# Layer with SSD mixer, pooling branch and top-4 of 32 experts

A Trainium2 kernel in raw Bass, and a series of changes to it. Each change is traced through the code, then its result is given.

The kernel runs one layer over 512 tokens: an SSD mixer in four groups, a pooling branch, a residual and norm, routing to 4 of 32 experts, and a closing gated block with a final norm. Each engine has its own queue, and counted semaphores order every hand-over; the tiles of projections and transposes are numbered by `PROJ` and `TRAN` and alternate between two PSUM banks each. In the expert part Vector builds slots of 128 rows per expert, Pool gathers rows into `xg` and scatters `y_sb`, Tensor multiplies, Scalar evacuates, and Sync streams the weights through `ring`. One pass over the 32 experts always runs, and `passes` repeats it under a branch while the largest row count exceeds `j * P`. Several semaphores start with a credit, such as 1 on `y_evac` and `y_free`, so that the first round of each loop can begin.

## The inputs

The reference program's inputs, by name, type and shape:

~~~text
x: float32 [1, 512, 1024]
p: float32 [1, 1, 512, 256]
mix_norm_g: float32 [1, 1024]
w_in: float32 [1, 1024, 8224]
conv_w: float32 [1, 4, 3072]
conv_b: float32 [1, 3072]
dt_bias: float32 [1, 32]
a_log: float32 [1, 32]
d_skip: float32 [1, 32]
ssd_norm_g: float32 [1, 2048]
w_ssd_out: float32 [1, 2048, 1024]
pool_w: float32 [1, 4, 256, 256]
pool_scale: float32 [1, 1024]
w_mix_out: float32 [1, 1024, 1024]
ffn_norm_g: float32 [1, 1024]
w_router: float32 [1, 1024, 32]
b_router: float32 [1, 32]
w_gate_up: float32 [1, 32, 1024, 2048]
b_gate_up: float32 [1, 32, 2048]
w_down: float32 [1, 32, 1024, 1024]
b_down: float32 [1, 32, 1024]
ple_norm_g: float32 [1, 1024]
w_ple_gate: float32 [1, 1024, 1024]
w_ple_proj: float32 [1, 256, 1024]
final_norm_g: float32 [1024]
~~~

## The kernel

This version passes the check below. Parts that the changes do not touch are left out, as marked.

~~~python
import numpy as np
from contextlib import ExitStack
import concourse.bass as bass
from concourse import mybir
F32 = mybir.dt.float32
BF16 = mybir.dt.bfloat16
I32 = mybir.dt.int32
U32 = mybir.dt.uint32
ACT = mybir.ActivationFunctionType
ALU = mybir.AluOpType
AX = mybir.AxisListType
P = 128
SEQ = 512
CH = SEQ // P
DM = 1024
KD = DM // P
DI = 2048
GR = 4
HG = 8
HEADS = GR * HG
HD = 64
GW = HG * HD
TAPS = 4
CT = 24
EPS = 1e-6
NE = 32
TOPK = 4
PASSES = SEQ // P
CHUNKS = 12
ROWS = SEQ * TOPK
LIMIT, ALPHA = 7.0, 1.702
# ... lines 32 to 38 left out
DPLE = 256
BIG = 1.0e30
class Link:
    def __init__(self, eng, sem):
        self.eng, self.sem, self.n, self.base = eng, sem, 0, 0
    def __call__(self, ins):
        self.n += 1
        ins.then_inc(self.sem, 1)
        self.eng.wait_ge(self.sem, self.base + self.n)
def projection_order():
    order = [("dt",)]
# ... lines 50 to 55 left out
    for q in range(4):
        order += [(k, q, i) for k in ("GS", "GP", "PO", "SO") for i in range(2)]
    order += [("MO", c, h) for c in range(CH) for h in range(2)]
    order += [("PP", c, h) for c in range(CH) for h in range(2)]
    return order
def fillers(g, c):
    if g + 1 < GR:
        n = g + 1
        return ([("X", n, 0), ("X", n, 1), ("X", n, 2)], [("X", n, 3), ("B", n), ("C", n)],
                [("Z", n, 0), ("Z", n, 1)], [("Z", n, 2), ("Z", n, 3)])[c]
    return [("U", c, 0), ("U", c, 1)]
def transpose_order():
    order = [("par",)] + [("h", c, h) for c in range(CH) for h in range(2)]
    for g in range(GR):
        order += [("xs", g, c) for c in range(CH)] + [("bt", g)]
        if g:
            order += [("y", g - 1, c) for c in range(CH)]
    order += [("y", GR - 1, c) for c in range(CH)]
    order += [("h2", c, h) for c in range(CH) for h in range(2)]
    order += [("p", c) for c in range(CH)]
    return order
PROJ = {k: i for i, k in enumerate(projection_order())}
TRAN = {k: i for i, k in enumerate(transpose_order())}
CONV = [k for k in projection_order() if k[0] in "XBC"]
CONVN = {k: i for i, k in enumerate(CONV)}
def weight_order():
    order = [(k + str(g), s) for g in range(GR) for k, s in (("X", 0), ("BC", 1), ("Z", 2))]
    order += [("U0", 0), ("U1", 2), ("PW", 1)]
    for q in range(4):
        order += [(f"G{q}", 0), (f"SO{q}", 2)]
    return order + [("M0", 0), ("M1", 2), ("PJ", 1)]
LAST_TILE = {f"X{g}": ("X", g, 3) for g in range(GR)} | {f"BC{g}": ("C", g) for g in range(GR)}
LAST_TILE |= {f"Z{g}": ("Z", g, 3) for g in range(GR)}
LAST_TILE |= {"U0": ("U", 1, 1), "U1": ("U", 3, 1), "PW": ("PO", 3, 1)}
LAST_TILE |= {f"G{q}": ("GP", q, 1) for q in range(4)} | {f"SO{q}": ("SO", q, 1) for q in range(4)}
LAST_TILE |= {"M0": ("MO", 3, 1), "M1": ("MO", 3, 1), "PJ": ("PP", 3, 1)}
LOADS = weight_order()
SLOT = dict(LOADS)
DMAS = {k: 2 if k[0] in "BG" else 4 if k == "PW" else 1 for k, _ in LOADS}
LOAD_COUNT = {k: 16 * sum(DMAS[j] for j, t in LOADS[:i + 1] if t == s) for i, (k, s) in enumerate(LOADS)}
PASS_T = 2 + 4 * NE
def program(nc, x, p, mix_norm_g, w_in, conv_w, conv_b, dt_bias, a_log, d_skip, ssd_norm_g,
# ... lines 98 to 101 left out
    with ctx:
        top = [-(-nc.sbuf_base // 64) * 64]
        def here(name, shape, dt):
            off = top[0]
            top[0] = -(-(off + int(np.prod(shape[1:])) * mybir.dt.size(dt)) // 64) * 64
            assert top[0] <= nc.sbuf_usable_end, name
            return nc.alloc_sbuf_tensor_at(name, shape, dt, offset=off)
        def sem(name):
            return ctx.enter_context(nc.semaphore(name))
# ... lines 111 to 131 left out
        wr = here("wr", [P, KD, NE], F32)
        pp_off = top[0]
        pp = here("pp", [P, CH, DM], F32)
        arena = top[0]
        top[0] = pp_off
        w_slot = [here("w_slot0", [P, 2 * KD * 256], F32), None, None]
        w_slot[1] = here("w_slot1", [P, KD * 256], F32)
        w_slot[2] = here("w_slot2", [P, 2 * KD * 256], F32)
        yT_off = top[0]
        xn = here("xn", [P, CH, DM], F32)
        top[0] = yT_off
        yT = here("yT", [P, DI // P, SEQ], F32)
        after_yT = top[0]
        top[0] = yT_off
        h2 = here("h2", [P, CH, DM], F32)
        fgain = here("fgain", [P, DM], F32)
        prow = here("prow", [P, CH, DPLE], F32)
        pT = here("pT", [P, 2, SEQ], F32)
        junk2 = here("junk2", [P, DM], F32)
        assert top[0] <= after_yT
        top[0] = after_yT
        hT = here("hT", [P, KD, SEQ], F32)
        x_off = top[0]
        xsT = here("xsT", [P, 4, SEQ], F32)
        xs_tok = here("xs_tok", [P, CH, GW], F32)
        top[0] = x_off
        X = here("X", [P, CH, DM], F32)
        bT = [here(f"bT{i}", [P, SEQ], F32) for i in range(2)]
        cT = [here(f"cT{i}", [P, SEQ], F32) for i in range(2)]
        b_tok = here("b_tok", [P, CH, P], F32)
        zs_off = top[0]
        zs = [here(f"zs{i}", [P, CH, GW], F32) for i in range(2)]
        top[0] = zs_off
        mT = here("mT", [P, KD, SEQ], F32)
        arow_off = top[0]
        arow = [here(f"arow{i}", [P, HG, P], F32) for i in range(2)]
        top[0] = arow_off
        gsig = [here(f"gsig{i}", [P, SEQ], F32) for i in range(4)]
        seg = [here(f"seg{i}", [P, HG, P], F32) for i in range(2)]
# ... lines 171 to 175 left out
        acc = [here(f"acc{i}", [P, SEQ], F32) for i in range(2)]
        pooled_off = top[0]
        pooled = here("pooled", [P, KD, SEQ], F32)
        top[0] = pooled_off
        braw = here("braw", [3 * NE, 3 * DM], F32)
        praw1 = here("praw1", [P, P], F32)
        praw2 = here("praw2", [32, P], F32)
        top[0] = pooled_off + KD * SEQ * 4
        win = [here(f"win{i}", [P, 16 + SEQ], F32) for i in range(3)]
        invc = here("invc", [P, 16], F32)
        dtb = here("dtb", [P, HEADS], F32)
        aexp = here("aexp", [P, HEADS], F32)
        dsk = here("dsk", [P, HEADS], F32)
        wdt = here("wdt", [P, KD, HEADS], F32)
        acum = here("acum", [P, CH, HEADS], F32)
        eacum = here("eacum", [P, CH, HEADS], F32)
        dstate = here("dstate", [P, CH, HEADS], F32)
        cdecay = here("cdecay", [P, CH, HEADS], F32)
        dta = here("dta", [P, CH, HEADS], F32)
        dt_v = [here(f"dt_v{i}", [P, CH, HEADS], F32) for i in range(6)]
        dtt = dt_v[0]
        acumT = here("acumT", [HEADS, SEQ], F32)
        junk_y = here("junk_y", [P, GW], F32)
        yss = here("yss", [P, 4 * GR], F32)
        yrs = here("yrs", [P, 4 * GR], F32)
        top[0] = arena
        ring = [here(f"ring{i}", [P, 2 * DM], F32) for i in range(CHUNKS)]
        xg = here("xg", [P, DM], F32)
        xgT = here("xgT", [P, KD, P], F32)
        gate_sb = here("gate_sb", [P, 512], F32)
        up_sb = here("up_sb", [P, 512], F32)
        sig_sb = here("sig_sb", [P, 512], F32)
        act_sb = here("act_sb", [P, 2, 512], F32)
        actT = here("actT", [P, KD, P], F32)
        y_sb = here("y_sb", [P, DM], F32)
        onehot = [here(f"onehot{i}", [P, CH, P], BF16) for i in range(2)]
        icur = here("icur", [P, 1], I32)
        dcur = here("dcur", [P, 1], I32)
        wpg = [here(f"wpg{i}", [P, KD, 512], F32) for i in range(2)]
        lg = here("lg", [P, CH, NE], F32)
        mx8 = here("mx8", [P, CH, 8], F32)
        ix8 = here("ix8", [P, CH, 8], U32)
        ixf = here("ixf", [P, CH, TOPK], F32)
        oh = here("oh", [P, CH, TOPK, NE], F32)
        chosen = here("chosen", [P, CH, NE], F32)
        slotv = here("slotv", [P, NE, 4], F32)
        rt = [here(f"rt{i}", [P, CH * NE], F32) for i in range(2)]
        cmax = here("cmax", [P, 1], F32)
        top[0] = arena
        yr = [here(f"yr{i}", [P, TOPK, DM], F32) for i in range(2)]
        x2 = [here(f"x2_{i}", [P, DM], F32) for i in range(2)]
        h3 = here("h3", [P, DM], F32)
        h3T = here("h3T", [P, KD, P], F32)
        ogain = here("ogain", [P, DM], F32)
        gt = here("gt", [P, DM], F32)
        junk3 = here("junk3", [P, DM], F32)
        o_sb = [here(f"o_sb{i}", [P, DM], F32) for i in range(2)]
        bank = [ctx.enter_context(nc.psum_tensor(f"bank{i}", [P, 512], F32)) for i in range(8)]
        pbank, tbank = bank[0:2], bank[2:4]
        cb_ps, yd_ps, yo_ps, st_ps = bank[4:8]
        lg_ps, rk_ps, cn_ps = bank[4], bank[5], bank[6]
        gu_ps, et_ps, dn_ps, sl_ps = bank[0:4], bank[4:6], bank[6:8], bank[7]
        acum_rows = nc.dram_tensor("acum_rows", [HEADS, SEQ], F32, kind="Internal").ap()
        x1_rows = nc.dram_tensor("x1_rows", [SEQ, DM], F32, kind="Internal").ap()
        h_rows = nc.dram_tensor("h_rows", [SEQ, DM], F32, kind="Internal").ap()
        y_rows = nc.dram_tensor("y_rows", [ROWS + P, DM], F32, kind="Internal").ap()
        x_v = x[0].rearrange("(c p) d -> p c d", p=P)
        out_v = out[0].rearrange("(c p) d -> p c d", p=P)
        win_v = w_in[0].rearrange("(k p) f -> p k f", p=P)
# ... lines 245 to 248 left out
        x_loaded = [sem(f"x_loaded{c}") for c in range(CH)]
        par_loaded, bias_loaded, gain_loaded = sem("par_loaded"), sem("bias_loaded"), sem("gain_loaded")
        dtw_loaded, p_loaded, x_again = sem("dtw_loaded"), sem("p_loaded"), sem("x_again")
        w_loaded = [sem(f"w_loaded{i}") for i in range(3)]
# ... lines 253 to 263 left out
        acc_init, silu_done = sem("acc_init"), sem("silu_done")
        seg_done, mask_done, decay_done = sem("seg_done"), sem("mask_done"), sem("decay_done")
        cb_done, m_done, xd_done = sem("cb_done"), sem("m_done"), sem("xd_done")
        yd_done, st_done, yo_done = sem("yd_done"), sem("st_done"), sem("yo_done")
        state_done, y_done, y_squares = sem("state_done"), sem("y_done"), sem("y_squares")
        y_ms, y_sqrt, yn_done = sem("y_ms"), sem("y_sqrt"), sem("yn_done")
        win_sum, pooled_done = sem("win_sum"), sem("pooled_done")
        merged = sem("merged")
        x1_squares, x1_sqrt, h2_done = sem("x1_squares"), sem("x1_sqrt"), sem("h2_done")
        rows_stored = sem("rows_stored")
        logits_mm, chosen_done, rank_mm = sem("logits_mm"), sem("chosen_done"), sem("rank_mm")
        slot_step = sem("slot_step")
        route_in, route_exp, route_done = sem("route_in"), sem("route_exp"), sem("route_done")
        onehot_done, onehot_used, slots_done = sem("onehot_done"), sem("onehot_used"), sem("slots_done")
        e_loaded = [sem(f"e_loaded{i}") for i in range(CHUNKS)]
        chunk_used, xg_loaded = sem("chunk_used"), sem("xg_loaded")
        et_done, et_free, gu_read = sem("et_done"), sem("et_free"), sem("gu_read")
        sig_done, act_done, y_evac, y_stored = sem("sig_done"), sem("act_done"), sem("y_evac"), sem("y_stored")
        idx_done = sem("idx_done")
        y_free = sem("y_free")
        passed = {e.engine: sem(f"passed_{n}") for e, n in ((nc.gpsimd, "pool"), (nc.tensor, "pe"), (nc.vector, "dve"))}
        moe_dve, moe_end = sem("moe_dve"), sem("moe_end")
        pg_loaded = sem("pg_loaded")
        yr_loaded = [sem("yr_loaded0"), sem("yr_loaded1")]
        x2_done, x3_done, f_squares, f_ms, f_sqrt, h3_done = sem("x2_done"), sem("x3_done"), sem("f_squares"), sem("f_ms"), sem("f_sqrt"), sem("h3_done")
        ft_done, ft_free, pg_done, pg_read, o_done = sem("ft_done"), sem("ft_free"), sem("pg_done"), sem("pg_read"), sem("o_done")
        ogain_loaded = sem("ogain_loaded")
        out_stored = [sem("out_stored0"), sem("out_stored1")]
        block = ctx.enter_context(nc.Block())
        def wait_proj(eng, key):
            eng.wait_ge(proj_done, PROJ[key] + 1)
        def free_proj(ins, key):
            return ins.then_inc(pfree[PROJ[key] % 2], 1)
        def wait_proj_read(eng, key):
            eng.wait_ge(pfree[PROJ[key] % 2], PROJ[key] // 2 + 1)
        def wait_tran(eng, key):
            eng.wait_ge(tran_done, TRAN[key] + 1)
        def free_tran(ins, key):
            return ins.then_inc(tfree[TRAN[key] % 2], 1)
        def wait_tran_read(eng, key):
            eng.wait_ge(tfree[TRAN[key] % 2], TRAN[key] // 2 + 1)
        def pb(key):
            return pbank[PROJ[key] % 2]
        def tb(key):
            return tbank[TRAN[key] % 2]
        def alone(eng):
            eng.sem_inc(passed[eng.engine], 1)
        def conv_dst(key):
            g = key[1]
            return {"X": lambda: xsT[:, key[2], :], "B": lambda: bT[g % 2][:, :],
                    "C": lambda: cT[g % 2][:, :]}[key[0]]()
        def conv_tile(key):
            g = key[1]
            return {"X": 4 * g + (key[2] if len(key) > 2 else 0), "B": 16 + g, "C": 20 + g}[key[0]]
        def passes(eng):
            with eng.Fori(1, PASSES) as j:
                rows = eng.value_load(maxcount[0:1, 0:1], min_val=0, max_val=SEQ)
                with eng.If(rows > j * P):
                    yield j
                eng.nop()
        @block.sync
        def _(sp):
            for c in range(CH):
                sp.dma_start(X[:, c, :], x_v[:, c, :]).then_inc(x_loaded[c], 16)
            sp.dma_start(wdt[:, :, :], win_v[:, :, DT0:DT0 + HEADS]).then_inc(dtw_loaded, 16)
            def load(k, s):
                full = w_slot[s][:, :]
# ... lines 331 to 382 left out
            with sp.Fori(0, NE) as e:
                expert_weights(e, e)
            sp.wait_ge(route_done, 1)
            for j in passes(sp):
                with sp.Fori(0, NE) as e:
                    expert_weights(j * NE + e, e)
            sp.wait_ge(moe_end, 1)
            sp.dma_start(ogain[:, :], final_norm_g.partition_broadcast(P)).then_inc(ogain_loaded, 16)
            for c in range(CH):
                if c >= 2:
# ... lines 393 to 400 left out
            for i in range(2):
                sp.wait_ge(out_stored[i], 16 * CH // 2)
        @block.gpsimd
        def _(pool):
            g = nc.gpsimd
            step = Link(pool, pool_step)
            for m, v in ((ident, 0.0), (upper, 1.0), (strict, 1.0), (ones, 1.0), (sel, 0.0),
# ... lines 408 to 424 left out
            for c in range(CH):
                iot(tokv[:, c, :, 0], [[0, NE]], base=0, channel_multiplier=1)
                iot(tokv[:, c, :, 1], [[0, NE]], base=P * c, channel_multiplier=0)
            pool.sem_inc(consts_done, 1)
            pool.wait_ge(bias_loaded, 16 * 6)
            for rows in (3 * NE, 2 * NE, NE):
# ... lines 431 to 433 left out
            def row_load(s):
                gg, c = divmod(s, CH)
                if s >= 2:
                    pool.wait_ge(seg_done, s - 1)
                pool.dma_start(arow[s % 2][:, :, :],
                               acum_rows[gg * HG:gg * HG + HG, c * P:c * P + P].partition_broadcast(P)
                               ).then_inc(arow_loaded[s % 2], 16)
# ... lines 441 to 465 left out
                    for i in range(2):
                        t = 2 * c + i
                        wait_proj_read(pool, ("U", c, i))
                        src, k = 0, 1
                        for n in range(c + 1):
                            dst = 1 + n % 2
                            o = g.tensor_tensor(win[dst][:, 16:], win[src][:, 16:], win[src][:, 16 - k:16 + SEQ - k],
                                                ALU.add)
                            if n < c:
                                step(o)
                            src, k = dst, 2 * k
                        o.then_inc(win_sum, 1)
            pool.wait_ge(y_done, GR * CH)
            pool.dma_start(X[:, :, :], x_v).then_inc(x_again, 16)
            wait_proj(pool, ("SO", 3, 1))
            pool.dma_start(fgain[:, :], ffn_norm_g[0].partition_broadcast(P)).then_inc(gain_loaded, 16)
            pool.dma_start(prow[:, :, :], p[0, 0].rearrange("(c p) d -> p c d", p=P)).then_inc(p_loaded, 16)
            def gather(m, col, steps):
                if not (isinstance(m, int) and m == 0):
                    pool.wait_ge(xg_loaded, 16 * m)
                    alone(pool)
                g.tensor_copy(icur[:, :], col).then_inc(idx_done, 1)
                pool.wait_ge(idx_done, steps)
                alone(pool)
                g.indirect_dma_start(out=xg[:, :], out_offset=None, in_=h_rows,
                                     in_offset=bass.IndirectOffsetOnAxis(ap=icur[:, 0:1], axis=0)
                                     ).then_inc(xg_loaded, 16)
            def scatter(n, col, steps):
                pool.wait_ge(y_evac, n + 2)
                alone(pool)
                g.tensor_copy(dcur[:, :], col).then_inc(idx_done, 1)
                pool.wait_ge(idx_done, steps)
                alone(pool)
                g.indirect_dma_start(out=y_rows, out_offset=bass.IndirectOffsetOnAxis(ap=dcur[:, 0:1], axis=0),
                                     in_=y_sb[:, :], in_offset=None).then_inc(y_stored, 16)
                pool.wait_ge(y_stored, 16 * n + 16)
                pool.sem_inc(y_free, 1)
            def one_pass(j):
                m0, k0 = j * (NE + 1), j * (2 * NE + 1)
                pool.wait_ge(slots_done, j + 1)
                gather(m0, tok_idx[:, 0:1], k0 + 1)
                with pool.Fori(0, NE) as e:
                    pool.wait_ge(et_done, j * PASS_T + 2 + e * 4)
                    gather(m0 + e + 1, tok_idx[:, bass.ds(e + 1, 1)], k0 + 2 + e * 2)
                    scatter(j * NE + e, dst_idx[:, bass.ds(e, 1)], k0 + 3 + e * 2)
            pool.sem_inc(y_free, 1)
            pool.wait_ge(rows_stored, 16 * 2 * CH)
            one_pass(0)
            pool.wait_ge(route_done, 1)
            for j in passes(pool):
                pool.wait_ge(et_done, j * PASS_T)
                one_pass(j)
            pool.wait_ge(y_stored, 16 * NE)
            pool.sem_inc(moe_end, 1)
        @block.scalar
        def _(act):
            a = nc.scalar
# ... lines 523 to 549 left out
            def silu(key):
                wait_proj_read(act, key)
                a.activation(conv_dst(key), acc[CONVN[key] % 2][:, :], ACT.Silu).then_inc(silu_done, 1)
# ... lines 553 to 588 left out
            def squares(s):
                gg, c = divmod(s, CH)
                act.wait_ge(y_done, s + 1)
                if s:
                    act.wait_ge(y_squares, s)
                a.activation(junk_y[:, :], zs[gg % 2][:, c, :], ACT.Square,
                             accum_out=yss[:, s:s + 1]).then_inc(y_squares, 1)
            def y_root(gg):
                act.wait_ge(y_ms, gg + 1)
                a.activation(yrs[:, 4 * gg:4 * gg + 4], yrs[:, 4 * gg:4 * gg + 4], ACT.Sqrt).then_inc(y_sqrt, 1)
# ... lines 599 to 624 left out
            for c in range(CH):
                wait_proj_read(act, ("MO", c, 1))
                a.activation(junk2[:, :], X[:, c, :], ACT.Square, accum_out=ss[:, c:c + 1]).then_inc(x1_squares, 1)
                act.wait_ge(x1_squares, c + 1)
# ... lines 629 to 652 left out
            def evacuate(u, b, dst):
                act.wait_ge(et_done, u + 1)
                a.activation(dst, et_ps[b][:, :].rearrange("p (k t) -> p k t", k=4), ACT.Copy).then_inc(et_free, 1)
            def sigmoid(n, h):
                act.wait_ge(gu_read, 2 * n + h + 3)
                a.activation(sig_sb[:, :], gate_sb[:, :], ACT.Sigmoid, scale=ALPHA).then_inc(sig_done, 1)
            def one_pass(j):
                u0, n0 = j * PASS_T, j * NE
                for h in range(2):
                    evacuate(u0 + h, h, xgT[:, 4 * h:4 * h + 4, :])
                with act.Fori(0, NE) as e:
                    n, u = n0 + e, u0 + 2 + e * 4
                    sigmoid(n, 0)
                    evacuate(u, 0, actT[:, 0:4, :])
                    sigmoid(n, 1)
                    for h in range(2):
                        evacuate(u + 1 + h, 1 - h, xgT[:, 4 * h:4 * h + 4, :])
                    evacuate(u + 3, 1, actT[:, 4:8, :])
                    act.wait_ge(chunk_used, n * CHUNKS + 2 * CHUNKS)
                    act.wait_ge(y_free, n + 1)
                    a.activation(y_sb[:, 0:512], dn_ps[0][:, :], ACT.Copy)
                    a.activation(y_sb[:, 512:], dn_ps[1][:, :], ACT.Copy).then_inc(y_evac, 1)
            act.sem_inc(y_evac, 1)
            one_pass(0)
            act.wait_ge(route_done, 1)
            for j in passes(act):
                one_pass(j)
            act.wait_ge(moe_end, 1)
            for c in range(CH):
# ... lines 682 to 691 left out
                a.activation(rstd[:, c:c + 1], rstd[:, c:c + 1], ACT.Sqrt).then_inc(f_sqrt, 1)
        @block.vector
        def _(dve):
            v = nc.vector
            step = Link(dve, dve_step)
            def mean_eps(dst, src, n):
                return v.tensor_scalar(dst, src, 1.0 / n, EPS, ALU.mult, ALU.add)
# ... lines 699 to 707 left out
            def scaled(key, dst, gains):
                wait_tran(dve, key)
                free_tran(v.tensor_tensor(dst, tb(key)[:, :].rearrange("p (k t) -> p k t", k=4),
                                          gains.unsqueeze(2).to_broadcast([P, 4, P]), ALU.mult), key)
# ... lines 712 to 734 left out
            def convolve(key):
                n, a = conv_tile(key), acc[CONVN[key] % 2]
                dve.wait_ge(acc_init, CONVN[key] + 1)
                for back in (1, 2, 3):
                    tap = 8 + (TAPS - 1 - back) * CT + n
                    o = v.scalar_tensor_tensor(a[:, back:], pb(key)[:, 0:SEQ - back], par1[:, tap:tap + 1],
                                               a[:, back:], ALU.mult, ALU.add)
                    if back < 3:
                        step(o)
                free_proj(o, key)
            def pool_mean(key):
                c, i = key[1:]
                m, width, s = 2 * c + i, 2 ** (c + 1), win[1 + c % 2]
                dve.wait_ge(win_sum, m + 1)
                step(v.scalar_tensor_tensor(pooled[:, m, :], s[:, 16:], 1.0 / width, win[0][:, 16:],
                                            ALU.mult, ALU.subtract))
                step(v.tensor_tensor(pooled[:, m, 0:width], s[:, 16:16 + width], invc[:, 0:width], ALU.mult))
                v.tensor_tensor(pooled[:, m, 0:width], pooled[:, m, 0:width], win[0][:, 16:16 + width],
                                ALU.subtract).then_inc(pooled_done, 1)
            def y_norm(gg):
                dve.wait_ge(y_squares, 4 * gg + 4)
                r = yrs[:, 4 * gg:4 * gg + 4]
                mean_eps(r, yss[:, 4 * gg:4 * gg + 4], GW).then_inc(y_ms, 1)
                dve.wait_ge(y_sqrt, gg + 1)
                step(v.reciprocal(r, r))
                for c in range(CH):
                    z = zs[gg % 2][:, c, :]
                    v.tensor_scalar(z, z, yrs[:, 4 * gg + c:4 * gg + c + 1], None, ALU.mult).then_inc(yn_done, 1)
            def y_out(gg):
                for c in range(CH):
                    scaled(("y", gg, c), yT[:, 4 * gg:4 * gg + 4, c * P:c * P + P], par2[:, 8 + 4 * gg:12 + 4 * gg])
# ... lines 766 to 815 left out
            for q in range(4):
                for i in range(2):
# ... lines 818 to 820 left out
                    wait_proj_read(dve, ("GP", q, i))
                    free_proj(v.scalar_tensor_tensor(mT[:, m, :], pb(key)[:, :], par2[:, m:m + 1],
                                                     gsig[2 + i][:, :], ALU.mult, ALU.mult), key)
                for i in range(2):
# ... lines 825 to 830 left out
                    wait_proj_read(dve, ("PO", q, i))
                    v.tensor_tensor(mT[:, m, :], mT[:, m, :], acc[0][:, :], ALU.add).then_inc(merged, 1)
                    dve.wait_ge(merged, m + 1)
            dve.wait_ge(x_again, 16)
            dve.wait_ge(gain_loaded, 16)
            for c in range(CH):
                for h in range(2):
                    key = ("MO", c, h)
                    xx = X[:, c, h * 512:h * 512 + 512]
                    wait_proj(dve, key)
# ... lines 841 to 845 left out
                step(v.reciprocal(r, r))
                wait_proj_read(dve, ("MO", c, 1))
                v.scalar_tensor_tensor(h2[:, c, :], X[:, c, :], r, fgain[:, :], ALU.mult, ALU.mult
                                       ).then_inc(h2_done, 1)
# ... lines 850 to 875 left out
            step(v.tensor_reduce(cmax[:, :], cn_ps[:, 0:NE], AX.X, ALU.max))
            v.tensor_copy(maxcount[:, :], cmax[:, :]).then_inc(route_done, 1)
            dve.wait_ge(route_exp, 1)
            step(v.tensor_reduce(rt[1][:, 0:CH], wx, AX.X, ALU.add))
            step(v.reciprocal(rt[1][:, 0:CH], rt[1][:, 0:CH]))
            step(v.tensor_tensor(wts[:], wx, rt[1][:, 0:CH].unsqueeze(2).to_broadcast([P, CH, TOPK]), ALU.mult))
            def slots(j, base):
                link = Link(dve, slot_step)
                link.base = base
                with dve.Fori(0, NE // 2) as e:
                    for i in range(2):
                        n = j * NE + e * 2 + i
                        dve.wait_ge(onehot_used, n + 1)
                        v.tensor_tensor(onehot[i][:], slotrow[:, :].unsqueeze(1).to_broadcast([P, CH, P]),
                                        rankm[:, :, bass.ds(e * 2 + i, 1)].to_broadcast([P, CH, P]),
                                        ALU.is_equal).then_inc(onehot_done, 1)
                dve.wait_ge(onehot_used, j * NE + NE + 2)
                link(v.tensor_copy(slotv[:], sl_ps[:, 0:4 * NE].rearrange("p (e f) -> p e f", f=4)))
                tok, full = rt[0][:, 0:NE], rt[1][:, 0:NE]
                link(v.tensor_tensor(tok, slotv[:, :, 0], slotv[:, :, 1], ALU.add))
                link(v.tensor_copy(tok_idx[:, 0:NE], tok))
                link(v.scalar_tensor_tensor(tok, tok, float(TOPK), slotv[:, :, 2], ALU.mult, ALU.add))
                link(v.tensor_scalar(full, slotv[:, :, 3], -1.0, 1.0, ALU.mult, ALU.add))
                v.scalar_tensor_tensor(dst_idx[:, :], full, slotdump[:, 0:1], tok, ALU.mult, ALU.add
                                       ).then_inc(slots_done, 1)
                return link.n
            def activate(n, h, link):
                dve.wait_ge(chunk_used, n * CHUNKS + CHUNKS + 4 * h + 4)
                link(v.tensor_scalar(gate_sb[:, :], gu_ps[2 * h][:, :], LIMIT, None, ALU.min))
                v.tensor_scalar(up_sb[:, :], gu_ps[2 * h + 1][:, :], LIMIT, -LIMIT, ALU.min, ALU.max
                                ).then_inc(gu_read, 1)
                dve.wait_ge(gu_read, 2 * n + h + 3)
                link(v.scalar_tensor_tensor(up_sb[:, :], up_sb[:, :], 1.0, gate_sb[:, :], ALU.add, ALU.mult))
                dve.wait_ge(sig_done, 2 * n + h + 1)
                v.tensor_tensor(act_sb[:, h, :], up_sb[:, :], sig_sb[:, :], ALU.mult).then_inc(act_done, 1)
            def one_pass(j):
                with dve.Fori(0, NE) as e:
                    n = j * NE + e
                    link = Link(dve, moe_dve)
                    link.base = n * 4
                    activate(n, 0, link)
                    activate(n, 1, link)
            dve.sem_inc(gu_read, 2)
            per_slots = slots(0, 0)
            one_pass(0)
            for j in passes(dve):
                dve.wait_ge(y_free, j * NE + 1)
                v.tensor_scalar(rankm[:], rankm[:], float(-P), None, ALU.add).then_inc(slot_step, 1)
                dve.wait_ge(slot_step, j * (per_slots + 1))
                alone(dve)
                slots(j, j * (per_slots + 1))
                one_pass(j)
            dve.wait_ge(moe_end, 1)
            dve.wait_ge(ogain_loaded, 16)
            def root(c, k):
                r = rstd[:, c:c + 1]
                dve.wait_ge(f_squares, k)
                mean_eps(r, ss[:, c:c + 1], DM).then_inc(f_ms, 1)
                dve.wait_ge(f_sqrt, k)
                step(v.reciprocal(r, r))
                return r
            for c in range(CH):
                xx = x2[c % 2][:, :]
                dve.wait_ge(yr_loaded[c % 2], 32 * (c // 2 + 1))
                for k in range(TOPK):
                    o = v.scalar_tensor_tensor(xx, yr[c % 2][:, k, :], wts[:, c, k:k + 1], xx, ALU.mult, ALU.add)
                    if k < TOPK - 1:
                        step(o)
                o.then_inc(x2_done, 1)
                r = root(c, 2 * c + 1)
                v.tensor_scalar(h3[:, :], xx, r, None, ALU.mult).then_inc(h3_done, 1)
                for h in range(2):
                    dve.wait_ge(ft_done, 2 * c + h + 1)
                    v.tensor_tensor(h3T[:, 4 * h:4 * h + 4, :], et_ps[h][:, :].rearrange("p (k t) -> p k t", k=4),
# ... lines 950 to 957 left out
                v.scalar_tensor_tensor(o_sb[c % 2][:, :], xx, r, ogain[:, :], ALU.mult, ALU.mult).then_inc(o_done, 1)
        @block.tensor
        def _(pe):
            t = nc.tensor
            def tile(key, parts):
                i = PROJ[key]
                if i >= 2:
                    pe.wait_ge(pfree[i % 2], i // 2)
                for n, (a, b) in enumerate(parts):
                    o = t.matmul(pb(key)[:, :], a, b, start=n == 0, stop=n == len(parts) - 1)
                o.then_inc(proj_done, 1)
            def loaded(k, per=1):
                pe.wait_ge(w_loaded[SLOT[k]], LOAD_COUNT[k])
            def turned(key, blocks):
                i = TRAN[key]
                if i >= 2:
                    pe.wait_ge(tfree[i % 2], i // 2)
                for n, b in enumerate(blocks):
                    r, w = b.shape
                    o = t.transpose(tb(key)[0:w, n * P:n * P + r], b, ident[0:r, 0:r])
                o.then_inc(tran_done, 1)
# ... lines 979 to 993 left out
            o.then_inc(proj_done, 1)
            w512 = lambda s: w_slot[s][:, :].rearrange("p (k f) -> p k f", k=KD)
            def project(key):
                kind, a = key[0], key[1]
                if kind == "X":
                    loaded(f"X{a}")
                    tile(key, [(w512(0)[:, k, key[2] * P:key[2] * P + P], hT[:, k, :]) for k in range(KD)])
                elif kind in "BC":
                    loaded(f"BC{a}")
                    off = 0 if kind == "B" else P
                    tile(key, [(w512(1)[:, k, off:off + P], hT[:, k, :]) for k in range(KD)])
                elif kind == "Z":
                    loaded(f"Z{a}")
                    c = key[2]
                    tile(key, [(hT[:, k, c * P:c * P + P], w512(2)[:, k, :]) for k in range(KD)])
                elif kind == "U":
                    m = 2 * a + key[2]
                    loaded(f"U{m // 4}")
                    w = w512(2 * (m // 4))
                    tile(key, [(w[:, k, m % 4 * P:m % 4 * P + P], hT[:, k, :]) for k in range(KD)])
                else:
                    loaded(f"G{a}")
                    off = (0 if kind == "GS" else 256) + key[2] * P
                    tile(key, [(w512(0)[:, k, off:off + P], hT[:, k, :]) for k in range(KD)])
            order = projection_order()
            for key in order[1:11]:
# ... lines 1020 to 1062 left out
            for q in range(4):
                for kind in ("GS", "GP"):
                    for i in range(2):
                        project((kind, q, i))
                if q == 0:
                    for cc in range(CH):
                        pe.wait_ge(yn_done, 4 * (GR - 1) + 1 + cc)
                        turned(("y", GR - 1, cc), [zs[(GR - 1) % 2][:, cc, j * P:j * P + P] for j in range(4)])
                loaded("PW")
                pe.wait_ge(pooled_done, 8)
                pw = w_slot[1][:, :].rearrange("p (g i o) -> p g i o", g=4, i=2)
                for i in range(2):
                    tile(("PO", q, i), [(pw[:, q, k, i * P:i * P + P], pooled[:, 2 * q + k, :]) for k in range(2)])
                if q == 0:
                    for cc in range(CH):
                        wait_tran_read(pe, ("y", GR - 1, cc))
                loaded(f"SO{q}")
                so = w_slot[2][:, :].rearrange("p (k f) -> p k f", k=2 * KD)
                for i in range(2):
                    tile(("SO", q, i), [(so[:, k, i * P:i * P + P], yT[:, k, :]) for k in range(2 * KD)])
            pe.wait_ge(merged, 8)
            def mix_out(c):
                for h in range(2):
                    loaded(f"M{h}")
                    tile(("MO", c, h), [(mT[:, k, c * P:c * P + P], w512(2 * h)[:, k, :]) for k in range(KD)])
            mix_out(0)
            for c in range(CH):
                if c + 1 < CH:
                    mix_out(c + 1)
                pe.wait_ge(h2_done, c + 1)
                for h in range(2):
                    turned(("h2", c, h), [h2[:, c, (4 * h + k) * P:(4 * h + k + 1) * P] for k in range(4)])
                for h in range(2):
                    wait_tran_read(pe, ("h2", c, h))
                for k in range(KD):
                    o = t.matmul(lg_ps[:, c * NE:c * NE + NE], hT[:, k, c * P:c * P + P], wr[:, k, :],
                                 start=k == 0, stop=k == KD - 1)
                o.then_inc(logits_mm, 1)
            pe.wait_ge(p_loaded, 16)
            for c in range(CH):
                turned(("p", c), [prow[:, c, k * P:k * P + P] for k in range(2)])
            loaded("PJ")
            pj = w_slot[1][:, :].rearrange("p (k f) -> p k f", k=2)
            for c in range(CH):
                wait_tran_read(pe, ("p", c))
                for h in range(2):
                    tile(("PP", c, h), [(pT[:, k, c * P:c * P + P], pj[:, k, h * 512:h * 512 + 512]) for k in range(2)])
            pe.wait_ge(chosen_done, 1)
            for c in range(CH):
# ... lines 1112 to 1117 left out
            def turn(u, b, blocks):
                pe.wait_ge(et_free, u + 1)
                for n, k in enumerate(blocks):
                    o = t.transpose(et_ps[b][:, n * P:n * P + P], k, ident[:, :])
                o.then_inc(et_done, 1)
            def bias(bnk, e, col):
                t.matmul(bnk[:, :], sel[:, bass.ds(e, 1)].to_broadcast([3 * NE, P]), bparts[:, col:col + 512],
                         start=True, stop=False)
            def rows_in(u, first, m):
                pe.wait_ge(xg_loaded, 16 * m + 16)
                for h in range(2):
                    turn(u + h, (first + h) % 2, [xg[:, (4 * h + k) * P:(4 * h + k + 1) * P] for k in range(4)])
# ... lines 1130 to 1147 left out
                    pe.wait_ge(act_done, 2 * n + h + 1)
                    turn(u + 3 * h, h, [act_sb[:, h, k * P:k * P + P] for k in range(4)])
                    if h == 0:
                        pe.wait_ge(y_evac, n + 1)
                        for s in range(2):
                            bias(dn_ps[s], e, 2 * DM + s * 512)
                    pe.wait_ge(et_free, u + 3 * h + 3)
                    for q in range(2):
                        i = 8 + 2 * h + q
                        pe.wait_ge(e_loaded[i], 32 * n + 32)
                        w = ring[i][:, :].rearrange("p (k f) -> p k f", k=2)
                        for k in range(2):
                            for s in range(2):
                                o = t.matmul(dn_ps[s][:, :], actT[:, 4 * h + 2 * q + k, :],
                                             w[:, k, s * 512:s * 512 + 512], start=False, stop=h == 1 and q == 1 and k == 1)
                        o.then_inc(chunk_used, 1)
                    if h == 0:
                        rows_in(u + 1, 1, j * (NE + 1) + e + 1)
            def one_pass(j):
                pe.wait_ge(y_evac, j * NE + 1)
                alone(pe)
                with pe.Fori(0, NE // 2) as e:
                    for i in range(2):
                        pe.wait_ge(onehot_done, j * NE + e * 2 + i + 1)
                        for c in range(CH):
                            o = t.matmul(sl_ps[:, bass.ds((e * 2 + i) * 4, 4)], onehot[i][:, c, :],
                                         tokv[:, c, bass.ds(e * 2 + i, 1), :].squeeze(1), start=c == 0, stop=c == CH - 1)
                        o.then_inc(onehot_used, 1)
                rows_in(j * PASS_T, 0, j * (NE + 1))
                with pe.Fori(0, NE) as e:
                    expert(j, e)
            pe.sem_inc(et_free, 2)
            pe.sem_inc(onehot_used, 2)
            pe.sem_inc(chunk_used, CHUNKS)
            pe.wait_ge(route_done, 1)
            for h in range(2):
                wait_proj_read(pe, ("PP", CH - 1, h))
            one_pass(0)
            for j in passes(pe):
                pe.wait_ge(slots_done, j)
                one_pass(j)
# ... lines 1189 to 1205 left out
def kernel(**inputs):
# ... lines 1207 to 1210 left out
    for name in ("x", "p", "mix_norm_g", "w_in", "conv_w", "conv_b", "dt_bias", "a_log", "d_skip", "ssd_norm_g",
# ... lines 1212 to 1216 left out
        args.append(nc.dram_tensor(f"in_{name}", a.shape, mybir.dt.from_np(a.dtype), kind="ExternalInput").ap())
    args.append(nc.dram_tensor("out_x", (1, SEQ, DM), F32, kind="ExternalOutput").ap())
# ... lines 1219 to 1222 left out
~~~

## The check

Each version is built for the chip and then run in the instruction-level simulator with its race detector on. The run must end, and the outputs must be finite and agree with the reference within bounds. A version can fail by a data race (a PSUM bank conflict among them), a semaphore race, a deadlock, NaN or inf, wrong values, a read of memory that it has not written, or a refusal by the build. The simulator fills memory that was never written with NaN and refuses most reads of bytes that still belong to an earlier tile.

## Change 1, to the kernel above

~~~diff
--- before.py
+++ after.py
@@ -198,6 +198,7 @@
         junk_y = here("junk_y", [P, GW], F32)
         yss = here("yss", [P, 4 * GR], F32)
         yrs = here("yrs", [P, 4 * GR], F32)
+        print("mixer end", top[0], nc.sbuf_usable_end)
         top[0] = arena
         ring = [here(f"ring{i}", [P, 2 * DM], F32) for i in range(CHUNKS)]
         xg = here("xg", [P, DM], F32)
@@ -281,7 +282,6 @@
         sig_done, act_done, y_evac, y_stored = sem("sig_done"), sem("act_done"), sem("y_evac"), sem("y_stored")
         idx_done = sem("idx_done")
         y_free = sem("y_free")
-        passed = {e.engine: sem(f"passed_{n}") for e, n in ((nc.gpsimd, "pool"), (nc.tensor, "pe"), (nc.vector, "dve"))}
         moe_dve, moe_end = sem("moe_dve"), sem("moe_end")
         pg_loaded = sem("pg_loaded")
         yr_loaded = [sem("yr_loaded0"), sem("yr_loaded1")]
@@ -306,8 +306,6 @@
             return pbank[PROJ[key] % 2]
         def tb(key):
             return tbank[TRAN[key] % 2]
-        def alone(eng):
-            eng.sem_inc(passed[eng.engine], 1)
         def conv_dst(key):
             g = key[1]
             return {"X": lambda: xsT[:, key[2], :], "B": lambda: bT[g % 2][:, :],
@@ -483,19 +481,15 @@
             def gather(m, col, steps):
                 if not (isinstance(m, int) and m == 0):
                     pool.wait_ge(xg_loaded, 16 * m)
-                    alone(pool)
                 g.tensor_copy(icur[:, :], col).then_inc(idx_done, 1)
                 pool.wait_ge(idx_done, steps)
-                alone(pool)
                 g.indirect_dma_start(out=xg[:, :], out_offset=None, in_=h_rows,
                                      in_offset=bass.IndirectOffsetOnAxis(ap=icur[:, 0:1], axis=0)
                                      ).then_inc(xg_loaded, 16)
             def scatter(n, col, steps):
                 pool.wait_ge(y_evac, n + 2)
-                alone(pool)
                 g.tensor_copy(dcur[:, :], col).then_inc(idx_done, 1)
                 pool.wait_ge(idx_done, steps)
-                alone(pool)
                 g.indirect_dma_start(out=y_rows, out_offset=bass.IndirectOffsetOnAxis(ap=dcur[:, 0:1], axis=0),
                                      in_=y_sb[:, :], in_offset=None).then_inc(y_stored, 16)
                 pool.wait_ge(y_stored, 16 * n + 16)
@@ -922,7 +916,6 @@
                 dve.wait_ge(y_free, j * NE + 1)
                 v.tensor_scalar(rankm[:], rankm[:], float(-P), None, ALU.add).then_inc(slot_step, 1)
                 dve.wait_ge(slot_step, j * (per_slots + 1))
-                alone(dve)
                 slots(j, j * (per_slots + 1))
                 one_pass(j)
             dve.wait_ge(moe_end, 1)
@@ -1081,14 +1074,14 @@
                 for i in range(2):
                     tile(("SO", q, i), [(so[:, k, i * P:i * P + P], yT[:, k, :]) for k in range(2 * KD)])
             pe.wait_ge(merged, 8)
-            def mix_out(c):
-                for h in range(2):
-                    loaded(f"M{h}")
-                    tile(("MO", c, h), [(mT[:, k, c * P:c * P + P], w512(2 * h)[:, k, :]) for k in range(KD)])
-            mix_out(0)
-            for c in range(CH):
-                if c + 1 < CH:
-                    mix_out(c + 1)
+            for c in range(CH + 1):
+                if c < CH:
+                    for h in range(2):
+                        loaded(f"M{h}")
+                        tile(("MO", c, h), [(mT[:, k, c * P:c * P + P], w512(2 * h)[:, k, :]) for k in range(KD)])
+                c -= 1
+                if c < 0:
+                    continue
                 pe.wait_ge(h2_done, c + 1)
                 for h in range(2):
                     turned(("h2", c, h), [h2[:, c, (4 * h + k) * P:(4 * h + k + 1) * P] for k in range(4)])
@@ -1165,7 +1158,6 @@
                         rows_in(u + 1, 1, j * (NE + 1) + e + 1)
             def one_pass(j):
                 pe.wait_ge(y_evac, j * NE + 1)
-                alone(pe)
                 with pe.Fori(0, NE // 2) as e:
                     for i in range(2):
                         pe.wait_ge(onehot_done, j * NE + e * 2 + i + 1)
~~~

The change adds a build-time print, removes the `passed` semaphores with every `alone` call, and folds `mix_out` into one loop over `CH + 1` in which `c` is lowered by one midway. Two things are to be checked: whether each loop-valued wait in `gather`, `scatter`, `slots` and `one_pass` still holds the instruction behind it, and whether the `MO` and `h2` tiles keep the order of `PROJ` and `TRAN`.

In the Pool `one_pass` the copies into `icur` and `dcur` raise `idx_done` 1 + 2 * 32 = 65 times a pass, and `k0` steps by 65, so `pool.wait_ge(idx_done, steps)` names the copy just issued. `gather` m waits for `16 * m`, the full count of the m gathers before it. Scatter n waits for `y_evac` at n + 2: the credit of 1 and n + 1 evacuations. `slots` makes 5 `link` calls and the `rankm` update adds 1, so `j * (per_slots + 1)` is 6j. The deleted `sem_inc` raised only `passed`, which leaves with it. Each wait keeps its place ahead of the guarded instruction in the same queue, so it still holds it.

The loop runs c from 0 to 4. It issues `MO` 0; `MO` 1, `h2` 0; `MO` 2, `h2` 1; `MO` 3, `h2` 2; `h2` 3, because `c -= 1` follows the `MO` tiles and `continue` drops c = -1. `range` rebinds c each turn. In each kind c rises 0 to 3 with h 0 then 1, as `projection_order` and `transpose_order` list the keys, so the counts `i // 2` meet their tiles.

Verdict: it passes the check.

Result: the version passed the check.

## Change 2, on top of change 1

~~~diff
--- before.py
+++ after.py
@@ -222,6 +222,7 @@
         slotv = here("slotv", [P, NE, 4], F32)
         rt = [here(f"rt{i}", [P, CH * NE], F32) for i in range(2)]
         cmax = here("cmax", [P, 1], F32)
+        print("experts end", top[0], nc.sbuf_usable_end)
         top[0] = arena
         yr = [here(f"yr{i}", [P, TOPK, DM], F32) for i in range(2)]
         x2 = [here(f"x2_{i}", [P, DM], F32) for i in range(2)]
@@ -488,12 +489,11 @@
                                      ).then_inc(xg_loaded, 16)
             def scatter(n, col, steps):
                 pool.wait_ge(y_evac, n + 2)
+                pool.wait_ge(y_stored, 16 * n + 16)
                 g.tensor_copy(dcur[:, :], col).then_inc(idx_done, 1)
                 pool.wait_ge(idx_done, steps)
                 g.indirect_dma_start(out=y_rows, out_offset=bass.IndirectOffsetOnAxis(ap=dcur[:, 0:1], axis=0),
                                      in_=y_sb[:, :], in_offset=None).then_inc(y_stored, 16)
-                pool.wait_ge(y_stored, 16 * n + 16)
-                pool.sem_inc(y_free, 1)
             def one_pass(j):
                 m0, k0 = j * (NE + 1), j * (2 * NE + 1)
                 pool.wait_ge(slots_done, j + 1)
~~~

The change adds a print, moves the `y_stored` wait in `scatter` ahead of the copy into `dcur`, and drops the `y_free` increment at its end. Two things are to be checked: whether `y_stored` can reach `16 * n + 16` before scatter `n` issues its own DMA, and whether `y_free` reaches every value that the Scalar copies into `y_sb` and the Vector passes wait for.

Scatter n issues the DMA that carries `.then_inc(y_stored, 16)`, so the scatters ahead of it give `16 * n`. The moved line `pool.wait_ge(y_stored, 16 * n + 16)` now stands before that DMA in the same queue. For n = 0 the count is 0 and 16 is asked; those 16 come from the DMA behind the wait. Scalar's credit and first evacuation bring `y_evac` to 2, so the Pool passes that wait and stops here.

The Pool has issued gathers 0 and 1, so `xg_loaded` ends at 32. Tensor, in expert 1, reaches `rows_in` with m = 2 and needs 48. Scalar's next `evacuate` needs the turns of that `rows_in`, and Vector's `activate` for expert 2 and Sync's next load of expert weights need Tensor's `chunk_used`. Every queue hangs on the Pool, which hangs on itself.

`y_free` is a second fault. It keeps its credit of 1, while Scalar asks for `n + 1`, which is 2 at expert 1. That wait lies behind the `evacuate` at which Scalar already stands, so the Pool's wait is met first.

Verdict: it deadlocks.

Result: the version deadlocked.

~~~text
DeadlockException: Deadlock detected!
simulate(): machine quiescent with 7 timeline(s) still parked — deadlock:
  Core 0: PL waits for an instruction of its own.
  The program has branches, so an instruction said to be still to come may never run.
  Core 0: PL is stuck at I-1040 (RegisterAlu, just before kernel.py:493): y_stored (Sem193) is 0 and must be >= 16. PL I-1046 (DMACopy, kernel.py:495) would add 16, but comes 4 instructions after this wait, on the same engine; 1 more instruction would add to it.
  Core 0: ACT is stuck at I-1661 (Activation, kernel.py:649): et_done (Sem187) is 7 and must be >= 8. PE I-4714 (Matmult, kernel.py:1114) adds 1 on each pass of its loop, and PE is stuck in that loop at I-4738; 9 more instructions would add to it.
[cut]
~~~

## Change 3, to the kernel above

~~~diff
--- before.py
+++ after.py
@@ -281,7 +281,6 @@
         sig_done, act_done, y_evac, y_stored = sem("sig_done"), sem("act_done"), sem("y_evac"), sem("y_stored")
         idx_done = sem("idx_done")
         y_free = sem("y_free")
-        passed = {e.engine: sem(f"passed_{n}") for e, n in ((nc.gpsimd, "pool"), (nc.tensor, "pe"), (nc.vector, "dve"))}
         moe_dve, moe_end = sem("moe_dve"), sem("moe_end")
         pg_loaded = sem("pg_loaded")
         yr_loaded = [sem("yr_loaded0"), sem("yr_loaded1")]
@@ -307,7 +306,7 @@
         def tb(key):
             return tbank[TRAN[key] % 2]
         def alone(eng):
-            eng.sem_inc(passed[eng.engine], 1)
+            eng.wait_ge(route_done, 1)
         def conv_dst(key):
             g = key[1]
             return {"X": lambda: xsT[:, key[2], :], "B": lambda: bT[g % 2][:, :],
~~~

The change removes the `passed` semaphores and makes `alone` a wait for `route_done` to reach 1 where it used to increment a semaphore. Two things are to be checked: whether `route_done` is raised without needing any engine that stands at an `alone` call, and whether the loop-valued waits before each `alone` call still hold the instruction that follows.

`route_done` is raised by Vector's `v.tensor_copy(maxcount[:, :], cmax[:, :]).then_inc(route_done, 1)`, which precedes `per_slots = slots(0, 0)` in that queue. Vector calls `alone` only inside its `passes` loop, after `one_pass(0)`. Tensor already runs `pe.wait_ge(route_done, 1)` before `one_pass(0)`. Pool's first call is in `gather`, behind `pool.wait_ge(slots_done, j + 1)`, and the first `slots_done` comes from the end of `slots(0, 0)`. The increment therefore sits behind no `alone` call. `wait_ge` takes nothing from the count, as Sync, Scalar and Tensor all wait for the same 1, so no circle can form.

The counted waits stay as printed: `xg_loaded` at `16 * m` for m earlier gathers, `idx_done` at 65 steps a pass, `y_evac` at n + 2 on Pool and at `j * NE + 1` on Tensor, `slot_step` at 6j on Vector. Each place now has, on one queue and in this order, the counted wait, the wait for `route_done` and the guarded instruction. The second wait adds a condition that holds from the first pass on and removes none, so each guarded instruction still follows its counted wait.

Verdict: it passes the check.

Result: the version passed the check.
